# A change to a kernel

A Trainium2 kernel in raw Bass. Each change is traced through the code before it is run; then its result is given, and at the end why.

## The inputs

From the reference program:

~~~python
D_MODEL = 1024
BATCH = 1
SEQ = 256
DEPTH = 2
D_MIX = D_MODEL
HEAD_DIM = 64
A_HEADS = 6
A_DIM = A_HEADS * HEAD_DIM
IDX_HEADS = 4
IDX_DIM = 64
TOPK_MAX = 256
Q_BLOCK = 128
B_HEADS = 6
B_DK = 64
B_DV = 64
B_DIM = B_HEADS * B_DV
HGRN_CHUNK = 64
C_GROUPS = 4
C_DIM = D_MIX - A_DIM - B_DIM
C_GROUP_DIM = C_DIM // C_GROUPS
C_CHUNK = 128
ROPE_THETA = 10000.0
F_DENSE = 2816
N_EXPERTS = 8
TOP_K = 2
F_EXPERT = 3584
N_DENSE = (DEPTH + 1) // 2
N_MOE = DEPTH // 2
EPS = 1e-6
IN_WIDTHS = (A_DIM, HEAD_DIM, HEAD_DIM, IDX_HEADS * IDX_DIM, IDX_DIM, IDX_HEADS, B_HEADS * B_DK, B_HEADS * B_DK, B_HEADS * B_DV, B_HEADS * B_DV, 2 * C_DIM)
IN_DIM = sum(IN_WIDTHS)
N_HEADS = 16
HEAD_DIM_2 = D_MODEL // N_HEADS
HD = N_HEADS * HEAD_DIM_2
ROT_DIM = HEAD_DIM_2 // 4
ROPE_THETA_2 = 500000.0
N_KV_GROUPS = 2
HEADS_PER_GROUP = N_HEADS // N_KV_GROUPS
CMP_LEN = 32
CMP_STRIDE = 16
CMP_HIDDEN = 256
SLC_LEN = 64
SLC_TOPK = 16
WIN = 512
D_FF = 2816
CONV_W = 3
RMS_EPS = 1e-6
def setup_inputs(seed=0):
    out = dict(first_inputs(seed))
    for name, value in second_inputs(seed + 1).items():
        if name != "x":
            out[name + "_2"] = value
    return out
def setup_inputs(seed=0):
    import zlib
    import numpy as np
    out = dict(_drawn_inputs(seed))
    spreads = {}
    factors = {'hgrn_out_norm': 5.776,
     'gmlp_vnorm_g': 6.969,
     'gmlp_vnorm_b': 5.397,
     'gmlp_b_s': 8.0,
     'a_norm_2': 4.771,
     'a_b_f_2': 2.905,
     'a_q_gain_2': 8.0,
     'a_k_gain_2': 7.431,
     'kv_norm_2': 8.0,
     'kc_pe_2': 8.0,
     'vc_pe_2': 62.87,
     'kc_gain_2': 22.422,
     'ks_gain_2': 8.0,
     'kw_gain_2': 8.0,
     'b_norm_2': 8.0,
     'b_b_gate_2': 47.689,
     'b_q_gain_2': 8.0,
     'f_norm_2': 2.732,
     'f_conv_b_2': 5.722}
    for name, (base, spread) in spreads.items():
        noise = np.random.default_rng([zlib.crc32(name.encode()), seed]).standard_normal(out[name].shape)
        drawn = base * np.exp(spread * noise) if base else spread * noise
        out[name] = __import__('jax').numpy.asarray(drawn.astype(out[name].dtype))
    for name, factor in factors.items():
        out[name] = (out[name] * factor).astype(out[name].dtype)
    return out
~~~

## The kernel

This version passes the check below. Parts that the changes do not touch are left out, as marked.

~~~python
from contextlib import ExitStack, contextmanager
import numpy as np
import concourse.bass as bass
from concourse import mybir
F32 = mybir.dt.float32
F32R = mybir.dt.float32r
I32 = mybir.dt.int32
U32 = mybir.dt.uint32
ALU = mybir.AluOpType
ACT = mybir.ActivationFunctionType
AX = mybir.AxisListType
P = 128
D = 1024
KC = D // P
T = 256
TB = T // P
HD = 64
# ... lines 18 to 29 left out
FA_DIM = 3 * D + HEADS2
# ... lines 31 to 34 left out
FG = 512
NT = FG // P
DG = 256
RAW = 6
HI = 4
SLOT = 2048
LEVELS = 7
AQ, AK, AV, IQ, IK, IW, BQ, BF, BI, BG, CU = 0, 384, 448, 512, 768, 832, 836, 1220, 1604, 1988, 2372
C_ID = 0
# ... lines 44 to 85 left out
        self.parts, self.nth, self.first, self.last, self._at = [], [], [], [], []
# ... lines 87 to 113 left out
    def got(self, sem, k=1):
        self.waited[sem] = self.waited.get(sem, 0) + k
        return self._value(self.waited[sem], sem)
    def sent(self, sem, k=1):
        self.signalled[sem] = self.signalled.get(sem, 0) + k
        return self._value(self.signalled[sem], sem)
    @contextmanager
    def loop(self, n, rates):
        before = (dict(self.waited), dict(self.signalled))
# ... lines 123 to 131 left out
def build(nc, a, consts, out):
    with ExitStack() as ctx:
        def semaphore(name):
            return ctx.enter_context(nc.semaphore(name))
# ... lines 136 to 157 left out
        overflow_pass, main_pass = Routed("over"), Routed("main")
        raw_full = [semaphore(f"raw_full{r}") for r in range(RAW)]
# ... lines 160 to 168 stand in the diff
        conv_free = semaphore("conv_free")
        cmp_free = semaphore("cmp_free")
        w_used = semaphore("w_used")
# ... lines 172 to 188 left out
        act_hi = semaphore("act_hi")
# ... lines 190 to 197 stand in the diff
        lb_ln = semaphore("lb_ln")
# ... lines 199 to 225 left out
        lin_evac = semaphore("lin_evac")
        rows_ready = semaphore("rows_ready")
# ... lines 228 to 235 left out
        cond_cols = semaphore("cond_cols")
# ... lines 237 to 257 left out
        dve_step = semaphore("dve_step")
# ... lines 259 to 273 stand in the diff
        ld_ws = semaphore("ld_ws")
        def sb(name, shape, dt=F32):
            return ctx.enter_context(nc.sbuf_tensor(name, shape, dt))
        with nc.sbuf_tensor("raw", [P, RAW, SLOT], F32) as raw:
            pass
        w_lo = sb("w_lo", [P, RAW, SLOT], F32R)
# ... lines 280 to 286 stand in the diff
        X = sb("X", [P, TB, D])
        with nc.sbuf_tensor("Z", [P, TB * FA_DIM], F32) as Zf:
            pass
        Z_lo = sb("Z_lo", [P, TB * FA_DIM], F32R)
        with nc.sbuf_tensor("mix", [P, TB, D], F32) as mix:
# ... lines 292 to 296 left out
        with nc.sbuf_tensor("arena", [P, 11520], F32) as arena:
            pass
        arena_r = sb("arena_r", [P, 11520], F32R)
        ps = ctx.enter_context(nc.psum_tensor("ps", [P, 8, 512], F32))
        ident = const[:, C_ID:C_ID + P]
# ... lines 302 to 305 left out
        H = Zf[:, 2048:4096].rearrange("p (b n) -> p b n", b=TB)
        H_lo = Z_lo[:, 2048:4096].rearrange("p (b n) -> p b n", b=TB)
        gain = Zf[:, 4096:5120]
# ... lines 309 to 319 left out
        sm = Cut(small)
        sumsq = sm(2)
        rstd = sm(2)
# ... lines 323 to 347 left out
        iw_half = sm(8, b=2)
        fa_logf = sm(32, b=2)
# ... lines 350 to 355 stand in the diff
# ... lines 356 to 426 left out
# ... lines 427 to 433 stand in the diff
# ... lines 434 to 481 left out
        def rows(w, c0, nk, f0, nf):
            return w[c0 * P:(c0 + nk) * P, f0:f0 + nf].rearrange("(k p) f -> p k f", p=P)
        def linear_slots(w, n):
            got = []
            for f0 in range(0, n, FG):
                nf = min(FG, n - f0)
                nk = KC if nf <= FG // 2 else KC // 2
                got += [(nk, nf, rows(w, c, nk, f0, nf)) for c in range(0, KC, nk)]
            return got
        block = ctx.enter_context(nc.Block())
# ... lines 492 to 505 stand in the diff
            s["kv"] = linear_slots(a["kv_w_2"], KV_DIM)
# ... lines 507 to 509 left out
            s["nsa_in"] = linear_slots(a["b_w_in_2"][0], NSA_DIM)
            s["nsa_out"] = linear_slots(a["b_w_out_2"][0], D)
# ... lines 512 to 518 stand in the diff
# ... lines 519 to 521 left out
        def gate_slot(g):
            return max(0, 3 * g - 1)
        LEN, BASE = [], {}
        for name in ORDER:
# ... lines 526 to 530 left out
            else:
# ... lines 532 to 541 stand in the diff
            got, sent = counts.got, counts.sent
            n = 0
            def load(src, nk, nf):
                nonlocal n
                r = n % RAW
                if n >= RAW:
                    sp.wait_ge(w_used, n - RAW + 1)
                dst = raw[:, r, 0:nk * nf].rearrange("p (k f) -> p k f", k=nk)
                sp.dma_start(dst, src).then_inc(raw_full[r], 16)
                n += 1
            def dense(wg, wu, wd):
                def down(g):
                    load(rows(wd, 2 * g, 2, 0, D), 2, D)
                for g in range(N_GROUPS):
                    load(rows(wg, 0, KC, g * DG, DG), KC, DG)
                    load(rows(wu, 0, KC, g * DG, DG), KC, DG)
                    if g:
                        down(g - 1)
                down(N_GROUPS - 1)
# ... lines 561 to 605 left out
            sp.dma_start(out[0].rearrange("(b p) n -> p b n", p=P), X[:, :, :]).then_inc(stored, 16)
            sp.wait_ge(stored, 16)
        @block.gpsimd
        def _(pool):
            counts = Counts(pool)
            got, sent = counts.got, counts.sent
            def load(dst, src, sem, **how):
# ... lines 613 to 624 stand in the diff
            load(posi[:, 2:4], a["positions_2"][0].rearrange("(b p) -> p b", p=P), ld_late,
                 allow_slow_non_contiguous=True)
            ends = a["positions_2"][0].rearrange("(n s) -> n s", s=16)[1:1 + N_CMP, 15:16]
            load(posi[0:N_CMP, 4:5], ends, ld_late, allow_slow_non_contiguous=True)
            load(router, a["moe_w_router"][0].rearrange("(c p) e -> p c e", p=P), ld_first)
# ... lines 630 to 658 stand in the diff
                load(dst, a[name][0].partition_broadcast(P), ld_lp)
# ... lines 660 to 679 left out
        def _(act):
# ... lines 681 to 695 left out
            def upto(k):
                while n[0] <= min(k, stop[0] - 1):
                    split()
            def linear(name):
                upto(BASE[name] + len(SL[name]) - 1 + HI - 1)
# ... lines 701 to 745 left out
            def to_columns(first=0, bank=0):
                for k in range(first // 2, 4):
                    c = max(first, 2 * k)
                    act.wait_ge(tr_psum, got(tr_psum))
                    act.activation(xT_hi[:, c:2 * k + 2, :],
                                   ps[:, bank + k, :].rearrange("p (k t) -> p k t", k=2)[:, c - 2 * k:2, :],
                                   ACT.Copy).then_inc(xT_hi_ready, 1)
            def square_sums(src):
                for b in range(TB):
                    act.wait_ge(x_ready, got(x_ready))
                    act.activation(H[:, b, :], src[:, b, :], ACT.Square, accum_out=sumsq[:, b:b + 1]).then_inc(sumsq_ready, 1)
            def root(x, times=1):
                for _ in range(times):
                    act.wait_ge(root_in, got(root_in))
                    act.activation(x, x, ACT.Sqrt).then_inc(root_out, 1)
            def norm(bank=0):
                square_sums(X)
                root(rstd)
                to_columns(bank=bank)
# ... lines 765 to 811 left out
            def dense(name, conv):
                for g in range(N_GROUPS):
# ... lines 814 to 816 left out
                    if conv:
                        act.wait_ge(conv_done, got(conv_done))
                        gate = cgate[:, h:h + 512]
                    else:
# ... lines 821 to 826 stand in the diff
                        act.wait_ge(w_used, BASE[name] + gate_slot(g - 1) + 3)
# ... lines 828 to 835 stand in the diff
# ... lines 836 to 839 left out
            def second_sines():
                act.wait_ge(angles_ready, got(angles_ready))
                for s in (sin2, cos2):
# ... lines 843 to 878 stand in the diff
# ... lines 879 to 893 left out
                if l:
                    log_of_sigmoid(h_t1)
                copy_heads(headsT.rearrange("p n t -> p (n t)"), [(4, 512), (5, 512), (6, 512), (7, 256)], P)
                act.wait_ge(w_used, base + len(SL[f"in{l}"]))
# ... lines 898 to 904 stand in the diff
# ... lines 905 to 911 left out
# ... lines 912 to 924 stand in the diff
                    act.activation(H_hi[:, :, :], H[:, :, :], ACT.Copy).then_inc(rows_high, 1)
# ... lines 926 to 947 left out
            log_of_sigmoid(stat_b)
            for i in range(2):
                upto(BASE["fa_in"] + 8 + 4 * i)
                act.wait_ge(lin_evac, 24 + 3 + 2 * i)
                x = zrows(FA_DIM)[:, :, i * D:(i + 1) * D]
                act.activation(head_sq, x, ACT.Square).then_inc(head_squares, 1)
                upto(BASE["fa_in"] + 10 + 2 * i)
                root(stat_a)
# ... lines 956 to 959 left out
            def conv_layer(name):
                act.wait_ge(conv_tr, got(conv_tr))
                act.activation(convT, ps[:, 7, 0:176], ACT.Copy).then_inc(conv_sb, 1)
# ... lines 963 to 1000 left out
        def _(pe):
# ... lines 1002 to 1010 left out
            def three(out_, lh, ll, rh, rl, start, stop):
# ... lines 1012 to 1018 stand in the diff
                while i < len(slots):
                    nk, nf, _ = slots[i]
                    per = KC // nk
                    if gi >= 2:
                        pe.wait_ge(lin_evac, got(lin_evac))
                    for part in range(per):
# ... lines 1025 to 1037 stand in the diff
                    if gi in between:
                        between[gi]()
# ... lines 1040 to 1062 stand in the diff
            due = []
            def columns(c):
# ... lines 1065 to 1071 stand in the diff
                    for k in range(first // 2, 4):
                        for c in range(max(first, 2 * k), 2 * k + 2):
                            last = pe.transpose(ps[:, bank + k, (c % 2) * T + b * P:(c % 2) * T + (b + 1) * P],
# ... lines 1075 to 1082 stand in the diff
                def transposed(i):
# ... lines 1084 to 1140 left out
                if rows_made is not None:
                    pe.wait_ge(lin_evac, rows_made)
                for k in range(n + 4):
# ... lines 1144 to 1146 left out
                        scores(k)
# ... lines 1148 to 1154 stand in the diff
                        for c in range(KC):
# ... lines 1156 to 1159 left out
                    last.then_inc(w_used, 1)
                def down(g):
# ... lines 1162 to 1171 left out
                    last.then_inc(w_used, 1)
# ... lines 1173 to 1178 stand in the diff
            def experts(to):
# ... lines 1180 to 1258 left out
            pe.wait_ge(ld_ident, 16)
            pe.wait_ge(cond_silu, got(cond_silu))
            pe.transpose(ps[:, 7, 0:KC], cond_rows, ident[0:KC, 0:KC]).then_inc(cond_tr, 1)
# ... lines 1262 to 1272 stand in the diff
                    for i, col in enumerate([AQ, AQ + P, AQ + 2 * P, None, IQ, IQ + P, None]):
                        for b in range(TB):
# ... lines 1275 to 1281 stand in the diff
                    for h in range(IDX_HEADS):
                        last = pe.matmul(ps[:, 4 + 2 * b + h % 2, (h // 2) * 256:(h // 2) * 256 + W],
                                         of_head(headsT, h)[:, 4 + h // 2, b * P:(b + 1) * P],
# ... lines 1285 to 1293 stand in the diff
                     [lambda c: z[:, c, AV:AV + HD]], None)
# ... lines 1295 to 1343 left out
                for h in range(B_HEADS):
# ... lines 1345 to 1347 left out
# ... lines 1348 to 1354 stand in the diff
                pe.transpose(ps[:, 1, 0:4], bs_rows, ident[0:4, 0:4]).then_inc(ws_tr, 1)
# ... lines 1356 to 1362 left out
# ... lines 1363 to 1373 stand in the diff
                        for x in (xT_hi, xT_lo):
# ... lines 1375 to 1509 left out
        def _(dve):
# ... lines 1511 to 1523 left out
            def upto(k):
                while n[0] <= min(k, stop[0] - 1):
                    split()
            def step(ins):
                ins.then_inc(dve_step, 1)
                dve.wait_ge(dve_step, sent(dve_step))
            def tt(o, x, y, op):
                step(dve.tensor_tensor(o, x, y, op))
# ... lines 1532 to 1536 left out
            def stt(o, x, s, y, op0, op1):
                step(dve.scalar_tensor_tensor(o, x, s, y, op0, op1))
# ... lines 1539 to 1553 left out
            def to_columns(first=0, bank=0):
                for k in range(first // 2, 4):
                    c = max(first, 2 * k)
                    dve.wait_ge(xT_hi_ready, got(xT_hi_ready))
                    dve.tensor_tensor(xT_lo[:, c:2 * k + 2, :],
                                      ps[:, bank + k, :].rearrange("p (k t) -> p k t", k=2)[:, c - 2 * k:2, :],
                                      xT_hi[:, c:2 * k + 2, :].bitcast(F32), ALU.subtract).then_inc(xT_ready, 1)
# ... lines 1561 to 1568 left out
            def inv_rms():
                dve.wait_ge(sumsq_ready, got(sumsq_ready, 2))
                inv_root(rstd, sumsq, D)
            def gain_loaded():
                gains[0] += 16
                dve.wait_ge(ld_gain, gains[0])
            def scale_with_gain():
                gain_loaded()
                stt(mod[:, 1, :], mod[:, 1, :], 1.0, gain, ALU.add, ALU.mult)
            def norm_rows(adaptive):
                scale = mod[:, 1, :] if adaptive else gain
                for b in range(TB):
                    last = dve.scalar_tensor_tensor(H[:, b, :], X[:, b, :], rstd[:, b:b + 1], scale, ALU.mult, ALU.mult)
                    if adaptive:
                        step(last)
                        last = dve.tensor_tensor(H[:, b, :], H[:, b, :], mod[:, 0, :], ALU.add)
                    last.then_inc(rows_ready, 1)
                    dve.wait_ge(rows_ready, sent(rows_ready))
            def norm():
                inv_rms()
                gain_loaded()
                norm_rows(False)
                to_columns(bank=4)
# ... lines 1592 to 1595 left out
                def evac(gi, bank, f, nf):
                    step(dve.tensor_copy(z[:, 0, f:f + nf], ps[:, bank, 0:nf]))
                    dve.tensor_copy(z[:, 1, f:f + nf], ps[:, bank + 1, 0:nf]).then_inc(lin_evac, 1)
                    dve.wait_ge(lin_evac, sent(lin_evac))
                return evac
            def into_residual(gate):
                def evac(gi, bank, f, nf):
# ... lines 1603 to 1613 left out
# ... lines 1614 to 1657 stand in the diff
                step(dve.tensor_copy(posf[:, 0:2], posi[:, 0:2]))
                for b in range(TB):
                    angles(posf[:, b:b + 1], const[:, C_INV1:C_INV1 + 32], 32, sin1[:, b, :], cos1[:, b, :])
                beat().then_inc(angles_ready, 1)
# ... lines 1662 to 1672 left out
            def beat():
                return dve.tensor_copy(tick[:, 1:2], tick[:, 0:1])
# ... lines 1675 to 1747 left out
            def dense(name, conv):
                for g in range(N_GROUPS):
# ... lines 1750 to 1769 left out
                    else:
                        upto(k + 1 + 2)
# ... lines 1772 to 1785 stand in the diff
                iota = const[:, C_IOTA:C_IOTA + P]
                def product(k):
                    dve.wait_ge(w_used, k + 1)
# ... lines 1789 to 1856 left out
            def add_gated(of):
                for b in range(TB):
                    tt(acc[:, b, :].rearrange("p (k n) -> p k n", k=2), of(b),
                       mod[:, 2, :].rearrange("p (k n) -> p k n", k=2), ALU.mult)
# ... lines 1861 to 1873 stand in the diff
                z = zrows(IN_DIM)
# ... lines 1875 to 2003 left out
                dve.tensor_tensor(V, V, vn_b.unsqueeze(1).to_broadcast([P, TB, C_DIM]), ALU.add).then_inc(v_normed, 1)
                dve.wait_ge(v_normed, sent(v_normed))
                dve.wait_ge(ld_ws, 32 * (l + 1))
                dve.tensor_tensor(ws, ws, const[:, C_M01:C_M01 + P].unsqueeze(1).to_broadcast([P, 4, P]), ALU.mult).then_inc(ws_masked, 1)
                dve.wait_ge(ws_masked, sent(ws_masked))
# ... lines 2009 to 2016 stand in the diff
# ... lines 2017 to 2026 left out
                dve.tensor_tensor(mix[:, :, 2 * BD:D], g_t, z[:, :, CU:CU + C_DIM], ALU.mult).then_inc(rows_ready, 1)
                dve.wait_ge(rows_ready, sent(rows_ready))
                beat().then_inc(lp_free, 1)
                dve.wait_ge(lp_free, sent(lp_free))
                beat().then_inc(gain_free, 1)
                dve.wait_ge(gain_free, sent(gain_free))
# ... lines 2033 to 2057 stand in the diff
                    stop[0] = ROUTED + EARLY_LO
                    dve.wait_ge(rows_high, 1)
                    dve.tensor_tensor(H_lo[:, :, :], H[:, :, :], H_hi[:, :, :].bitcast(F32), ALU.subtract).then_inc(rows_low, 1)
# ... lines 2061 to 2100 left out
                    with dve.Else():
                        for sem, total, more in ((w_lo_ready, ROUTED + EARLY_LO - len(WHOLE), MOE_SLOTS), (dve_step, made, added)):
                            dve.wait_ge(sem, total)
                            dve.sem_inc(sem, more)
# ... lines 2105 to 2110 stand in the diff
            dve.wait_ge(ld_gain, gains[0])
# ... lines 2112 to 2115 left out
            beat().then_inc(gain_free, 1)
# ... lines 2117 to 2318 left out
~~~

## The check

Each version is built for the chip and then run in the instruction-level simulator with its race detector on. The run must end, and the outputs must be finite and agree with the reference within bounds. A version can fail by a data race, a semaphore race, a deadlock, NaN or inf, wrong values, a read of memory that it has not written, or a refusal by the build. The simulator fills memory that was never written with NaN and refuses most reads of bytes that still belong to an earlier tile.

## Change 1, to the kernel above

~~~diff
--- before.py
+++ after.py
@@ -160,9 +160,11 @@
         w_lo_ready = semaphore("w_lo_ready")
         result = semaphore("result")
         gain_free = semaphore("gain_free")
-        bias_taken = semaphore("bias_taken")
-        own_gate_taken = semaphore("own_gate_taken")
-        bias_free = semaphore("bias_free")
+        vec_rows = semaphore("vec_rows")
+        vec_wide = semaphore("vec_wide")
+        vec_made = semaphore("vec_made")
+        vec_clear = semaphore("vec_clear")
+        ld_bias = [semaphore(f"ld_bias{i}") for i in range(2)]
         lp_free = semaphore("lp_free")
         lb_free = semaphore("lb_free")
         ws_free = semaphore("ws_free")
@@ -190,8 +192,6 @@
         angles_ready = semaphore("angles_ready")
         sines = semaphore("sines")
         cond_silu = semaphore("cond_silu")
-        cond_ready = semaphore("cond_ready")
-        cond_hi = semaphore("cond_hi")
         lb_diff = semaphore("lb_diff")
         lb_exp = semaphore("lb_exp")
         lb_sum = semaphore("lb_sum")
@@ -259,15 +259,12 @@
         stored = semaphore("stored")
         ld_first = semaphore("ld_first")
         ld_late = semaphore("ld_late")
-        ada_sums = semaphore("ada_sums")
-        cond_wide_ready = semaphore("cond_wide_ready")
         ld_cond = semaphore("ld_cond")
         ld_ident = semaphore("ld_ident")
         ld_const = semaphore("ld_const")
         ld_conv = semaphore("ld_conv")
         ld_cmp = semaphore("ld_cmp")
         ld_gain = semaphore("ld_gain")
-        ld_mod = semaphore("ld_mod")
         ld_x = semaphore("ld_x")
         ld_lb = semaphore("ld_lb")
         ld_lp = semaphore("ld_lp")
@@ -280,7 +277,7 @@
         w_hi = sb("w_hi", [P, HI, SLOT], F32R)
         xT_hi = sb("xT_hi", [P, KC, T], F32R)
         xT_lo = sb("xT_lo", [P, KC, T], F32R)
-        with nc.sbuf_tensor("cond_wide", [P, KC, P], F32) as cond_wide, nc.sbuf_tensor("gate_sums", [P, D], F32) as gate_sums:
+        with nc.sbuf_tensor("vec", [P, 2, FG], F32) as vec:
             pass
         aT_hi = sb("aT_hi", [P, NT, T], F32R)
         aT_lo = sb("aT_lo", [P, NT, T], F32R)
@@ -350,6 +347,7 @@
         fa_c = sm(32, b=2)
         bsT = sm(4)
         condT = sm(8)
+        two_rows = sm(1)
         ar = Cut(arena)
         mod = ar(3 * D, m=3)
         a1 = ar.at
@@ -427,7 +425,6 @@
         zn = Zf[:, TB * KV_DIM:TB * (KV_DIM + NSA_DIM)].rearrange("p (b n) -> p b n", b=TB)
         gain_n = Zf[:, 5120:6144]
         logits_of = arena[0:N_EXPERTS, 7424:7424 + T]
-        bias_late = arena[:, 8448:8448 + 3 * D]
         blk_hl = [[x[:, 2 * i:2 * i + 2, :].rearrange("p a t -> p (a t)")[:, 0:480] for x in (aT_hi, aT_lo)]
                   for i in range(2)]
         def pairs_of(bank):
@@ -492,14 +489,10 @@
         def linears():
             s = {}
             for l in range(2):
-                for half in range(2):
-                    s[f"ada{l}{half}"] = linear_slots(a["w_ada"][l, :, half * 3 * D:(half + 1) * 3 * D], 3 * D)
+                for v in range(6):
+                    s[f"ada{l}{v}"] = [(2, D, rows(a["w_ada"][l], 2 * q, 2, v * D, D)) for q in range(KC // 2)]
                 s[f"in{l}"] = linear_slots(a["w_in"][l], IN_DIM)
                 s[f"out{l}"] = linear_slots(a["w_out"][l], D)
-                s[f"own{l}"] = s[f"ada{l}0"][8:]
-                s[f"ada{l}0"] = s[f"ada{l}0"][:8]
-                s[f"gate{l}"] = s[f"ada{l}1"][10:]
-                s[f"ada{l}1"] = s[f"ada{l}1"][:10]
             s["fa_in"] = linear_slots(a["a_w_in_2"][0], FA_DIM)
             s["fa_in"] = s["fa_in"][-1:] + s["fa_in"][:-1]
             s["fa_out"] = linear_slots(a["a_w_out_2"][0], D)
@@ -512,7 +505,8 @@
             return s
         SL = linears()
         N_GROUPS = F_DENSE // DG
-        ORDER = ["ada00", "own0", "in0", "ada01", "out0", "gate0", "ffn0", "ada10", "own1", "in1", "ada11", "out1", "gate1", "over", "moe",
+        ORDER = ["ada01", "ada00", "in0", "ada02", "ada04", "ada03", "ada05", "out0", "ada11", "ffn0", "ada10", "in1",
+                 "ada12", "ada14", "ada13", "ada15", "out1", "over", "moe",
                  "fa_in", "fa_out", "conv0", "kv", "nsa_in", "kc", "vc", "nsa_out", "conv1"]
         E_GROUPS = F_EXPERT // FG
         GROUPS = [(e, g) for e in range(N_EXPERTS) for g in range(E_GROUPS)]
@@ -532,10 +526,12 @@
                 LEN += [SLOT] * (3 * N_GROUPS)
         ROUTED = BASE["over"]
         EARLY, EARLY_HI, EARLY_LO = RAW, HI, 2
-        WHOLE = [BASE[name] + i for name in ("own0", "ada01", "gate0", "own1", "ada11", "gate1") for i in range(len(SL[name]))]
-        WHOLE_BANKS = [0, 1, 2, 3, 4, 7]
-        def whole_slot(l, i):
-            return BASE[f"ada{l}1"] + i if i < 10 else BASE[f"gate{l}"] + i - 10
+        VECTORS = [name for name in ORDER if name.startswith("ada")]
+        WHOLE = [BASE[name] + i for name in VECTORS for i in range(len(SL[name]))]
+        VEC_BANK = [0, 1, 0, 1, 0, 4, 5, 0, 0, 1, 0, 4]
+        WIDE_BANK = [4, 2, 2, 2, 2, 6, 4, 2, 2, 2, 2, 6]
+        def vec_used(i):
+            return BASE[VECTORS[i]] + len(SL[VECTORS[i]])
         @block.sync
         def _(sp):
             counts = Counts(sp)
@@ -613,12 +609,17 @@
                 pool.dma_start(dst, src, **how).then_inc(sem, 16)
             load(cond_rows, a["c"][0].rearrange("(k p) -> k p", p=P), ld_cond)
             load(ident, consts[:, C_ID:C_ID + P], ld_ident)
+            def bias_rows(i):
+                l, v = int(VECTORS[i][3]), int(VECTORS[i][4])
+                load(vec[32:P:64, i % 2, :], a["b_ada"][l, v * D:(v + 1) * D].rearrange("(s f) -> s f", s=2), ld_bias[i % 2])
+            pool.wait_ge(vec_clear, 1)
+            bias_rows(0)
+            bias_rows(1)
+            pool.wait_ge(raw_full[1], 16)
+            load(X[:, :, :], a["x"][0].rearrange("(b p) n -> p b n", p=P), ld_x)
             pool.wait_ge(raw_full[3], 16)
-            load(arena[:, 0:3 * D], a["b_ada"][0, 0:3 * D].partition_broadcast(P), ld_mod)
-            load(X[:, :, :], a["x"][0].rearrange("(b p) n -> p b n", p=P), ld_x)
+            load(gain, a["g_norm_mix"][0].partition_broadcast(P), ld_gain)
             pool.wait_ge(raw_full[1], 32)
-            load(gain, a["g_norm_mix"][0].partition_broadcast(P), ld_gain)
-            pool.wait_ge(raw_full[5], 32)
             load(const[:, P:C_END], consts[:, P:C_END], ld_const)
             load(posi[:, 0:2], a["positions"][0].rearrange("(b p) -> p b", p=P), ld_first,
                  allow_slow_non_contiguous=True)
@@ -630,29 +631,29 @@
             def gain_row(src):
                 pool.wait_ge(gain_free, got(gain_free))
                 load(gain, src.partition_broadcast(P), ld_gain)
-            def ada_bias(l, half):
-                if half == 0:
-                    pool.wait_ge(bias_taken, got(bias_taken))
-                else:
-                    pool.wait_ge(bias_free, got(bias_free))
-                load(bias_late, a["b_ada"][l, half * 3 * D:(half + 1) * 3 * D].partition_broadcast(P),
-                     ld_mod)
+            def next_bias(i):
+                pool.wait_ge(vec_wide, i - 1)
+                bias_rows(i)
             for l in range(2):
                 if l:
                     gain_row(a["g_norm_mix"][l])
-                    ada_bias(l, 0)
                     pool.wait_ge(lp_free, got(lp_free))
                 load(onorm, a["hgrn_out_norm"][l].partition_broadcast(P), ld_lp)
                 load(vn_g, a["gmlp_vnorm_g"][l].partition_broadcast(P), ld_lp)
                 load(vn_b, a["gmlp_vnorm_b"][l].partition_broadcast(P), ld_lp)
                 if l:
+                    pool.wait_ge(w_used, BASE["ffn0"] + 3 * N_GROUPS)
+                    next_bias(7)
                     pool.wait_ge(lb_free, got(lb_free))
                     load(lb_rows, a["hgrn_lb_logits"].partition_broadcast(P), ld_lb)
+                for i in range(6 * l + 2, 6 * l + 6):
+                    next_bias(i)
                 pool.wait_ge(ws_free, got(ws_free))
                 load(ws, a["gmlp_w_s"][l].rearrange("g t s -> t g s"), ld_ws)
                 load(bs_rows, a["gmlp_b_s"][l], ld_ws)
-                ada_bias(l, 1)
                 gain_row(a["g_norm_ffn"][l])
+                if l == 0:
+                    next_bias(6)
             gain_row(a["g_final"])
             pool.wait_ge(lp_free, got(lp_free))
             for dst, name in ((qg, "a_q_gain_2"), (kg, "a_k_gain_2"), (bf_b, "a_b_f_2")):
@@ -821,6 +822,8 @@
                         act.wait_ge(w_used, k + 1)
                         gate = ps[:, g % 2 * 2, :]
                     act.activation(act_g[:, h:h + 512], gate, ACT.Silu).then_inc(silu_done, 1)
+                    if name == "ffn0" and g == 0:
+                        vec_over_rows(6)
                     if name == "ffn0" and g == 4:
                         second_sines()
                     if g >= 2:
@@ -828,8 +831,6 @@
                     act.wait_ge(act_prod, got(act_prod))
                     act.activation(aT_hi[:, h // T:h // T + 2, :], act_f[:, h:h + 512].rearrange("p (j t) -> p j t", j=2),
                                    ACT.Copy).then_inc(act_hi, 1)
-                if name == "ffn0":
-                    cond_columns()
                 upto(BASE[name] + 3 * N_GROUPS - 1 + HI - 1)
             def rotary_sines():
                 act.wait_ge(angles_ready, got(angles_ready))
@@ -843,36 +844,34 @@
                     act.activation(s, s, ACT.Sin).then_inc(sines, 1)
                 for s in (sinc, cosc):
                     act.activation(s[0:N_CMP, :], s[0:N_CMP, :], ACT.Sin).then_inc(sines, 1)
-            def cond_columns():
-                act.wait_ge(cond_ready, got(cond_ready))
-                act.activation(xT_hi[:, 0:4, :].rearrange("p a (b m) -> p (a b) m", b=2),
-                                         condT.unsqueeze(2).to_broadcast([P, KC, P]), ACT.Copy).then_inc(cond_hi, 1)
-            def conditioned(name):
-                upto(BASE[name] + 4)
-                act.activation(cond_wide[:, :, :], condT.unsqueeze(2).to_broadcast([P, KC, P]),
-                               ACT.Copy).then_inc(cond_wide_ready, 1)
-                upto(BASE[name] + 6)
+            def vec_row(i):
+                act.wait_ge(w_used, vec_used(i))
+                act.wait_ge(ld_bias[i % 2], 16 * (i // 2 + 1))
+                for s in range(2):
+                    last = act.activation(vec[64 * s:64 * s + 32, i % 2, :], ps[64 * s:64 * s + 32, VEC_BANK[i], :], ACT.Copy)
+                last.then_inc(vec_rows, 1)
+            def vec_over_rows(i):
+                act.wait_ge(vec_wide, i + 1)
+                w = WIDE_BANK[i]
+                v = int(VECTORS[i][4]) % 3
+                act.activation(mod[:, v, :].rearrange("p (k n) -> p k n", k=2), ps[:, w:w + 2, :],
+                               ACT.Copy).then_inc(vec_made, 1)
+            def conditioned(l):
+                if l == 0:
+                    act.wait_ge(vec_clear, 1)
+                    vec_row(0)
                 square_sums(X)
-                upto(BASE[name] + 7)
                 root(rstd)
-                linear(name)
-                upto(BASE["in" + name[3]])
+                vec_row(6 * l + 1)
+                upto(BASE[f"in{l}"])
                 to_columns(bank=4)
-            def whole_sums(l, groups):
-                for g in groups:
-                    act.wait_ge(w_used, whole_slot(l, 2 * g + 1) + 1)
-                    dst = gate_sums[:, 512 * g - 2048:512 * g - 1536] if g >= 4 else arena[:, 512 * g:512 * g + 512]
-                    act.activation(dst, ps[:, WHOLE_BANKS[g], :], ACT.Copy).then_inc(ada_sums, 1)
             def log_of_sigmoid(t):
                 act.wait_ge(lf_abs, got(lf_abs))
                 act.activation(t, t, ACT.Exp, scale=-1.0).then_inc(lf_exp, 1)
                 act.wait_ge(lf_exp, sent(lf_exp))
                 act.activation(t, t, ACT.Ln, bias=ones[:, 0:1]).then_inc(lf_ln, 1)
             for l in range(2):
-                if l == 0:
-                    upto(0)
-                    cond_columns()
-                conditioned(f"ada{l}0")
+                conditioned(l)
                 z = zrows(IN_DIM)
                 base = BASE[f"in{l}"]
                 upto(base + 5)
@@ -898,7 +897,13 @@
                 act.wait_ge(lin_evac, 10 + 12 * l)
                 act.activation(z[:, :, BG:BG + BD], z[:, :, BG:BG + BD], ACT.Silu).then_inc(gate_silu, 1)
                 act.activation(z[:, :, CU:CU + 2 * C_DIM], z[:, :, CU:CU + 2 * C_DIM], ACT.Gelu).then_inc(gelu_uv, 1)
-                whole_sums(l, range(4))
+                first = 6 * l + 2
+                vec_row(first)
+                vec_row(first + 1)
+                vec_over_rows(first)
+                vec_row(first + 2)
+                vec_over_rows(first + 1)
+                vec_over_rows(first + 2)
                 attend(dsa[l], att_bufs, att_T, dsa_places)
                 act.wait_ge(rec_tr, got(rec_tr))
                 act.activation(h_QK, ps[:, 5:8, :].rearrange("p k n -> p (k n)"), ACT.Copy).then_inc(rec_cols, 1)
@@ -912,13 +917,18 @@
                 act.activation(wsT.rearrange("p g n -> p (g n)"), ps[:, 0, :], ACT.Copy).then_inc(ws_sb, 1)
                 act.activation(bsT, ps[:, 1, 0:4], ACT.Copy).then_inc(ws_sb, 1)
                 root(stat_a[:, 0:12])
-                whole_sums(l, [4])
+                vec_row(6 * l + 5)
                 upto(BASE[f"out{l}"] + 1)
                 to_columns(3, bank=4)
                 linear(f"out{l}")
-                norm()
-                whole_sums(l, [5])
+                square_sums(X)
+                root(rstd)
+                vec_over_rows(6 * l + 5)
                 if l == 0:
+                    upto(BASE["ffn0"])
+                to_columns()
+                if l == 0:
+                    vec_row(6)
                     dense("ffn0", False)
                 else:
                     stop[0] = ROUTED + EARLY_HI
@@ -1012,7 +1022,7 @@
                 pe.matmul(out_, lh, rh, start=start, stop=False)
                 pe.matmul(out_, lh, rl, start=False, stop=False)
                 return pe.matmul(out_, ll, rh, start=False, stop=stop)
-            def linear(name, blocks=TB, cond=False, between={}):
+            def linear(name, blocks=TB, between={}):
                 f = gi = 0
                 slots = SL[name]
                 i = 0
@@ -1025,13 +1035,9 @@
                         hi, lo = slot(nk)
                         for k in range(nk):
                             c = part * nk + k
-                            if not cond:
-                                columns(c)
+                            columns(c)
                             for b in range(blocks):
-                                if cond:
-                                    xh, xl = (x[:, c // 2, c % 2 * P:c % 2 * P + P] for x in (xT_hi, xT_lo))
-                                else:
-                                    xh, xl = (x[:, c, b * P:(b + 1) * P] for x in (xT_hi, xT_lo))
+                                xh, xl = (x[:, c, b * P:(b + 1) * P] for x in (xT_hi, xT_lo))
                                 last = three(ps[:, 2 * (gi % 2) + b, 0:nf], xh, xl, hi[:, k, :], lo[:, k, :],
                                              c == 0, c == KC - 1)
                         last.then_inc(w_used, 1)
@@ -1040,23 +1046,27 @@
                     i += per
                     gi += 1
                 got(lin_evac, min(2, gi))
-            def whole(l, slots):
-                for i in slots:
-                    assert n[0] == whole_slot(l, i)
-                    whole_part(i, WHOLE_BANKS[i // 2])
-            def own_gate(l, slots):
-                for i in slots:
-                    assert n[0] == BASE[f"own{l}"] + i
-                    whole_part(i, 3 - i // 2)
-            def whole_part(i, bank):
+            def vector(i):
+                out_ = ps[:, VEC_BANK[i], :]
+                for q in range(KC // 2):
                     k = n[0]
+                    assert k == BASE[VECTORS[i]] + q
                     pe.wait_ge(raw_full[k % RAW], 16 * (k // RAW + 1))
                     n[0] += 1
-                    for c in range(4):
-                        last = pe.matmul(ps[:, bank, :], cond_wide[:, i % 2 * 4 + c, :],
-                                         raw[:, k % RAW, c * FG:(c + 1) * FG], start=i % 2 == 0 and c == 0,
-                                         stop=i % 2 == 1 and c == 3)
+                    w = raw[:, k % RAW, :].rearrange("p (c s f) -> p c s f", c=2, s=2)
+                    for c in range(2):
+                        for s in range(2):
+                            last = pe.matmul(out_[HD * s:HD * s + HD, :],
+                                             condT[:, 2 * q + c:2 * q + c + 1].to_broadcast([P, HD]), w[:, c, s, :],
+                                             start=q == 0 and c == 0, stop=q == KC // 2 - 1 and c == 1)
                     last.then_inc(w_used, 1)
+            def over_rows(i):
+                pe.wait_ge(vec_rows, i + 1)
+                for s in range(2):
+                    rows_ = slice(HD * s, HD * s + HD)
+                    last = pe.matmul(ps[:, WIDE_BANK[i] + s, :], two_rows[rows_, :].to_broadcast([HD, P]),
+                                     vec[rows_, i % 2, :], start=True, stop=True)
+                last.then_inc(vec_wide, 1)
             def turns(n_, bank):
                 for _ in range(n_):
                     pe.matmul(ps[:, bank, :], ident, const[:, 0:FG], start=True, stop=True)
@@ -1065,7 +1075,7 @@
                 while due and due[0] <= c // 2:
                     pe.wait_ge(xT_ready, got(xT_ready))
                     due.pop(0)
-            def to_columns(src, first=0, bank=0, blocks=True, beside=None):
+            def to_columns(src, first=0, bank=0, blocks=True):
                 for b in range(TB):
                     if b == 0 or blocks:
                         pe.wait_ge(rows_ready, got(rows_ready))
@@ -1075,8 +1085,6 @@
                                                 src[:, b, c * P:(c + 1) * P], ident)
                         if b == TB - 1:
                             last.then_inc(tr_psum, 1)
-                if beside:
-                    beside()
                 assert not due
                 due.extend(range(first // 2, 4))
             def attend(at, bufs, Ts, ops, rows_made=None):
@@ -1148,7 +1156,7 @@
                     if 0 <= k - 4 < n and at.parts[k - 4][0] != "heads":
                         sums(k - 4)
                 pe.wait_ge(att_taken, at.outs(n - 1))
-            def dense():
+            def dense(first=None):
                 def hidden(g, m):
                     hi, lo = slot(KC)
                     for j in range(2):
@@ -1173,6 +1181,8 @@
                 for g in range(N_GROUPS):
                     for m in range(2):
                         hidden(g, m)
+                    if g == 0 and first:
+                        first()
                     if g:
                         down(g - 1)
                 down(N_GROUPS - 1)
@@ -1262,11 +1272,13 @@
             for _ in range(8):
                 pe.matmul(ps[:, 6, 0:P], ident, ident, start=True, stop=True)
             for l in range(2):
-                pe.wait_ge(cond_cols, got(cond_cols))
-                linear(f"ada{l}0", 1, True)
-                pe.wait_ge(cond_wide_ready, l + 1)
-                own_gate(l, range(0, 2))
-                to_columns(H, bank=4, beside=lambda: own_gate(l, range(2, 4)))
+                if l == 0:
+                    pe.wait_ge(cond_cols, got(cond_cols))
+                    vector(0)
+                    over_rows(0)
+                vector(6 * l + 1)
+                over_rows(6 * l + 1)
+                to_columns(H, bank=4)
                 z = zrows(IN_DIM)
                 def head_columns():
                     pe.wait_ge(heads_ready, got(heads_ready))
@@ -1275,7 +1287,7 @@
                             x = k_twice[:, i // 4, b].rearrange("p s d -> p (s d)") if col is None else z[:, b, col:col + P]
                             last = pe.transpose(ps[:, 4 + i // 2, (i % 2) * T + b * P:(i % 2) * T + (b + 1) * P], x, ident)
                     last.then_inc(heads_tr, 1)
-                linear(f"in{l}", between={0: lambda: pe.wait_ge(own_gate_taken, 2 * l + 2), 4: head_columns})
+                linear(f"in{l}", between={4: head_columns})
                 pe.wait_ge(heads_sb, got(heads_sb, 4))
                 for b in range(TB):
                     W = (b + 1) * P
@@ -1285,9 +1297,17 @@
                                          of_head(headsT, h)[:, 6, 0:W], start=True, stop=True)
                     last.then_inc(idx_scores, 1)
                 pe.wait_ge(lin_evac, got(lin_evac, 0))
-                whole(l, range(0, 8))
+                first = 6 * l + 2
+                vector(first)
+                vector(first + 1)
+                over_rows(first)
+                vector(first + 2)
+                pe.wait_ge(vec_made, 5 * l + 1)
+                over_rows(first + 1)
+                pe.wait_ge(vec_made, 5 * l + 2)
+                over_rows(first + 2)
                 pe.wait_ge(idx_taken, got(idx_taken))
-                pe.wait_ge(ada_sums, got(ada_sums, 4))
+                pe.wait_ge(vec_made, 5 * l + 3)
                 attend(dsa[l], att_bufs, att_T, [
                     (lambda h, b=b, hb=hb: of_head(headsT, h)[:, 2 * hb + h // 2, b * P:(b + 1) * P],
                      lambda h, b=b: of_head(headsT, h)[:, 3, 0:(b + 1) * P],
@@ -1348,7 +1368,7 @@
                     pe.matmul(ps[:, 7, h * HD:(h + 1) * HD], h_AX[:, (h % 2 * 3 + h // 2) * P:][:, 0:P], v[0], start=True, stop=False)
                     last = pe.matmul(ps[:, 7, h * HD:(h + 1) * HD], A[1], v[1], start=False, stop=True)
                 last.then_inc(o_out, 1)
-                whole(l, range(8, 10))
+                vector(6 * l + 5)
                 pe.wait_ge(ws_masked, got(ws_masked))
                 for g in range(C_GROUPS):
                     pe.transpose(ps[:, 0, g * P:(g + 1) * P], ws[:, g, :], ident)
@@ -1363,11 +1383,12 @@
                 last.then_inc(spatial, 1)
                 to_columns(mix, 3, bank=4, blocks=False)
                 linear(f"out{l}")
-                whole(l, range(10, 12))
-                got(ada_sums, 2)
+                if l == 0:
+                    vector(6)
+                over_rows(6 * l + 5)
                 to_columns(H)
                 if l == 0:
-                    dense()
+                    dense(lambda: over_rows(6))
                 else:
                     for c in range(KC):
                         columns(c)
@@ -1614,44 +1635,27 @@
                     beat().then_inc(lin_evac, 1)
                     dve.wait_ge(lin_evac, sent(lin_evac))
                 return evac
-            mods = [0]
-            def condition():
-                beat().then_inc(cond_ready, 1)
-                dve.wait_ge(cond_ready, sent(cond_ready))
-                upto(0)
-                dve.wait_ge(cond_hi, got(cond_hi))
-                cb = condT.unsqueeze(2).to_broadcast([P, KC, P])
-                dve.tensor_tensor(xT_lo[:, 0:4, :].rearrange("p a (b m) -> p (a b) m", b=2), cb, xT_hi[:, 0:4, :].rearrange("p a (b m) -> p (a b) m", b=2).bitcast(F32), ALU.subtract).then_inc(cond_cols, 1)
-                dve.wait_ge(cond_cols, sent(cond_cols))
-            def ada(name):
-                flat = arena[:, 0:3 * D]
-                bias = flat if name == "ada00" else bias_late
-                def evac(gi, bank, f, nf):
-                    if gi == 0:
-                        mods[0] += 16
-                        dve.wait_ge(ld_mod, mods[0])
-                    dve.tensor_tensor(flat[:, f:f + nf], bias[:, f:f + nf], ps[:, bank, 0:nf], ALU.add).then_inc(lin_evac, 1)
-                    dve.wait_ge(lin_evac, sent(lin_evac))
-                def rows_in_memory():
+            def normed_for_mixers(l):
+                if l == 0:
                     dve.wait_ge(ld_x, 16)
                     beat().then_inc(x_ready, 2)
                     dve.wait_ge(x_ready, sent(x_ready, 2))
-                def rows_of_norm():
-                    scale_with_gain()
-                    norm_rows(True)
-                between = {2: inv_rms, 3: rows_of_norm}
-                if name == "ada00":
-                    between[1] = rows_in_memory
-                linear(name, evac, between, 0)
-                l = int(name[3])
+                inv_rms()
+                if l == 0:
+                    gain_loaded()
+                    dve.wait_ge(vec_wide, 1)
+                    two = [x.rearrange("p (k n) -> p k n", k=2) for x in (mod[:, 1, :], gain)]
+                    stt(two[0], ps[:, WIDE_BANK[0]:WIDE_BANK[0] + 2, :], 1.0, two[1], ALU.add, ALU.mult)
+                shift = WIDE_BANK[6 * l + 1]
+                for b in range(TB):
+                    stt(H[:, b, :], X[:, b, :], rstd[:, b:b + 1], mod[:, 1, :], ALU.mult, ALU.mult)
+                    h = H[:, b, :].rearrange("p (k n) -> p k n", k=2)
+                    if b == 0:
+                        dve.wait_ge(vec_wide, 6 * l + 2)
+                    dve.tensor_tensor(h, h, ps[:, shift:shift + 2, :], ALU.add).then_inc(rows_ready, 1)
+                    dve.wait_ge(rows_ready, sent(rows_ready))
                 upto(BASE[f"in{l}"])
                 to_columns(bank=4)
-                upto(BASE[f"in{l}"] + 1)
-                for i in range(2):
-                    dve.wait_ge(w_used, BASE[f"own{l}"] + 2 * i + 2)
-                    f = 2 * D + 512 * i
-                    dve.tensor_tensor(flat[:, f:f + 512], bias[:, f:f + 512], ps[:, 3 - i, :], ALU.add).then_inc(own_gate_taken, 1)
-                dve.wait_ge(own_gate_taken, 2 * l + 2)
             def first_angles():
                 dve.wait_ge(ld_const, 16)
                 dve.wait_ge(ld_first, 32)
@@ -1772,14 +1776,14 @@
                         dve.wait_ge(w_used, k + 2)
                     if name == "ffn0" and g == 3:
                         second_angles()
+                    if name == "ffn0" and g == 5:
+                        dve.wait_ge(vec_made, 5)
+                        scale_with_gain()
                     dve.wait_ge(silu_done, got(silu_done))
                     dve.tensor_tensor(act_f[:, cols], act_g[:, cols], up, ALU.mult).then_inc(act_prod, 1)
                     dve.wait_ge(act_hi, got(act_hi))
                     dve.tensor_tensor(aT_lo[:, h // T:h // T + 2, :], act_f[:, cols].rearrange("p (j t) -> p j t", j=2),
                                       aT_hi[:, h // T:h // T + 2, :].bitcast(F32), ALU.subtract).then_inc(act_ready, 1)
-                if name == "ffn0":
-                    dve.wait_ge(w_used, BASE[name] + gate_slot(N_GROUPS - 1) + 2)
-                    condition()
                 upto(BASE[name] + 3 * N_GROUPS - 1 + 2)
                 dve.wait_ge(w_used, BASE[name] + 3 * N_GROUPS)
             def experts(to, base):
@@ -1861,13 +1865,14 @@
                     dve.tensor_tensor(X[:, b, :], X[:, b, :], acc[:, b, :], ALU.add).then_inc(x_ready, 1)
                     dve.wait_ge(x_ready, sent(x_ready))
             step(dve.memset(tick, 0.0))
+            dve.memset(vec[:, :, :], 0.0).then_inc(vec_clear, 1)
+            dve.wait_ge(ld_ident, 16)
+            step(dve.tensor_reduce(two_rows, ident[:, 0:P:32], AX.X, ALU.add))
             dve.wait_ge(cond_tr, got(cond_tr))
-            step(dve.tensor_copy(condT, ps[:, 7, 0:KC]))
+            dve.tensor_copy(condT, ps[:, 7, 0:KC]).then_inc(cond_cols, 1)
             lp_loads = 0
             for l in range(2):
-                if l == 0:
-                    condition()
-                ada(f"ada{l}0")
+                normed_for_mixers(l)
                 if l:
                     beat().then_inc(lb_free, 1)
                     dve.wait_ge(lb_free, sent(lb_free))
@@ -2009,8 +2014,6 @@
                 dve.wait_ge(o_out, got(o_out))
                 for b in range(TB):
                     step(dve.tensor_copy(h_O[:, b, :], ps[:, 6 + b, 0:BD]))
-                beat().then_inc(bias_free, 1)
-                dve.wait_ge(bias_free, sent(bias_free))
                 tt(h_sq, h_O, h_O, ALU.mult)
                 step(dve.tensor_reduce(stat_a[:, 0:12], h_sq.rearrange("p b (h d) -> p (b h) d", d=HD), AX.X, ALU.add))
                 inv_root(stat_a[:, 0:12], stat_a[:, 0:12], HD)
@@ -2033,25 +2036,19 @@
                 upto(BASE[f"out{l}"])
                 to_columns(3, bank=4)
                 def shift_and_scale():
-                    mods[0] += 16
-                    dve.wait_ge(ld_mod, mods[0])
-                    dve.wait_ge(ada_sums, 6 * l + 4)
-                    tt(arena[:, 0:2 * D], arena[:, 0:2 * D], bias_late[:, 0:2 * D], ALU.add)
                     scale_with_gain()
                     if l:
                         step(dve.memset(acc, 0.0))
+                dve.wait_ge(vec_made, 5 * l + 3)
                 linear(f"out{l}", into_residual(True), {0: shift_and_scale})
-                if l == 0:
-                    upto(BASE["ffn0"])
                 inv_rms()
                 norm_rows(True)
                 gain_taken()
+                if l == 0:
+                    upto(BASE["ffn0"])
                 to_columns()
                 if l == 0:
                     upto(BASE["ffn0"] + 1)
-                dve.wait_ge(ada_sums, 6 * l + 6)
-                dve.tensor_tensor(mod[:, 2, :], gate_sums[:, :], bias_late[:, 2 * D:3 * D], ALU.add).then_inc(bias_taken, 1)
-                dve.wait_ge(bias_taken, sent(bias_taken))
                 if l == 0:
                     dense("ffn0", False)
                 else:
@@ -2105,6 +2102,7 @@
                             dve.wait_ge(sem, total + more)
                     stop[0] = len(LEN)
                     experts(main_pass, BASE["moe"])
+                dve.wait_ge(vec_made, 5 * l + 4)
                 add_gated(sums if l == 0 else lambda b: acc[:, b, :].rearrange("p (k n) -> p k n", k=2))
             inv_rms()
             gains[0] += 16
~~~

### Trace

1. The hunks, in order.
- Semaphores: `bias_taken`, `own_gate_taken`, `bias_free`, `cond_ready`, `cond_hi`, `ada_sums`, `cond_wide_ready`, `ld_mod` go. `vec_rows`, `vec_wide`, `vec_made`, `vec_clear`, `ld_bias[2]` come.
- SBUF: `cond_wide` and `gate_sums` become `vec` [P,2,512], over the bytes of `aT_hi`. `two_rows = sm(1)` is added and `bias_late` removed.
- Weights: `w_ada` is cut into six vectors a layer, four slots of 2x1024 each. `ORDER`, `WHOLE`, `VEC_BANK` and `WIDE_BANK` are new.
- Pool: bias rows go to partitions 32 and 96 of `vec`; the loads are reordered.
- ACT: `vec_row`, `vec_over_rows` and a new `conditioned`; `cond_columns` and `whole_sums` go.
- PE: `vector` and `over_rows`; `linear` loses `cond`; `dense(first)`.
- DVE: `ada` and `condition` become `normed_for_mixers`; the layer-1 scale moves into ffn0 at g = 5; waits on `vec_made`.

2. Space and slots. `vec` takes 2*512*4 = 4096 bytes, and `aT_hi` takes 4*256*4 = 4096 at the same address, so nothing grows there. `two_rows` takes one column of `small`, whose size is in left-out lines. A vector slot has nk*nf = 2*1024 = 2048 = `SLOT`, and the view `(c s f)` is 2*2*512. This closes as far as printed.

3. Does `vector(0)` compute the right rows? For q = 0..3 and c = 0,1 the column `condT[:, 2q+c]` is broadcast to 64 columns. Outputs go to partitions 0-63 and 64-127 of bank 0. Both halves set `start` at q = 0, c = 0. The Trainium skill's page on PSUM says that the zero region is the bank times the written quadrants, so the second start does not clear the first half's bits. Closed.

4. Does `over_rows` add the bias? `two_rows` sums `ident[:, 0:P:32]`, so it is 1 on partitions 0, 32, 64, 96 and 0 elsewhere. A contraction over 64 partitions gives the vector row plus the bias row. The other rows are zero from `dve.memset(vec[:, :, :], 0.0)`, copies of the sums, or later finite `aT_hi` data, all weighted 0. The two row tiles write different banks, `WIDE_BANK[i] + s`. `two_rows` is made before the `condT` copy that raises `cond_cols`, for which PE waits. Closed.

5. Reuse of `vec`. Bias i waits for `vec_wide >= i - 1`, which is `over_rows(i-2)`, the last reader of that half. ACT waits for `ld_bias[i % 2]` at 16*(i//2+1): i = 0 at 16, i = 4 at 48, i = 11 at 96. For i = 6 the half is `aT_hi[:, 0:2]`; `vec_over_rows(6)` comes on ACT before group 0's write to `aT_hi`. For i = 7 Pool waits for `BASE["ffn0"] + 3 * N_GROUPS`. Closed.

6. Start of layer 0. ACT runs `vec_row(0)` on bank 0 after `w_used >= 4`; PE writes banks 4,5 and raises `vec_wide` to 1. DVE's `stt` reads those with `gain`, one PSUM input only. `vector(1)` uses bank 1 and wide banks 2,3; DVE adds these after `vec_wide >= 2`. PE's transposes into 4..7 wait for `rows_ready`, after the read of 4,5. The second `rows_ready` precedes in0's group 1 on banks 2,3. Closed.

7. What did the removed `ada` linear count? Its evacuation read `...ALU.add).then_inc(lin_evac, 1)`. `s[f"ada{l}0"][:8]` left eight slots of nk = 4, nf = 512, so two per group: four groups, hence four increments of `lin_evac` per layer. The new `normed_for_mixers` raises `rows_ready` and never `lin_evac`. Every absolute wait on `lin_evac` therefore needs checking.

8. The count in layer 0. `IN_DIM` is 2372 + 512 = 2884. `linear_slots` cuts this at `FG` = 512 into 512*5 + 324, six groups. Each group's `evac` raises `lin_evac` once: `dve.tensor_copy(z[:, 1, f:f + nf], ps[:, bank + 1, 0:nf]).then_inc(lin_evac, 1)`. Before the change the value after in0 was 4 + 6 = 10, and out0 with two groups brought it to 12 per layer. After the change it is 6 after in0 and 8 after out0.

9. Who waits on an absolute value? ACT, in the mixers: `act.wait_ge(lin_evac, 10 + 12 * l)`. It is a context line, unchanged. At l = 0 it asks for 10. The old value of 10 matches 4 + 6 exactly, and 12 per layer matches 4 + 6 + 2. The later `act.wait_ge(lin_evac, 24 + 3 + 2 * i)` has the same old total, 24 for two layers, where the new total is 16. PE's waits go through `got` and shrink with the removed groups, so they still agree.

10. Can `lin_evac` reach 10 by another route while ACT waits? The next increments in program order come from `linear(f"out{l}", into_residual(True), ...)`, and that would give only 8. They cannot come first either: after in0 PE runs `vector(2)`, `vector(3)`, then `over_rows(2)`, which executes `pe.wait_ge(vec_rows, i + 1)` with i = 2, so `vec_rows >= 3`. Only ACT raises `vec_rows`, and its third raise is `vec_row(first)`, placed after the `lin_evac` wait. PE stops there. DVE can finish independent mixer work, but `dve.wait_ge(vec_made, 5 * l + 3)` stands before out0, and `vec_made` also comes from ACT behind the same wait. Pool stops at `next_bias(4)`, needing `vec_wide >= 3`. A closed cycle: ACT on DVE's `lin_evac`, DVE and PE on ACT. Could the left-out part of DVE's layer raise `lin_evac` four times? The passing version needed exactly ten from ada and in0, and the printed `evac` lines account for all ten.

11. Remaining places, briefly. `vec_made` runs 1..5 in layer 0 and 6..9 in layer 1, which agrees with 5l+1 to 5l+4. `vector(6)` on bank 5 and `over_rows(5)` on 6,7 follow the column reads, through the `xT_ready` waits in out0. `over_rows(6)` on 4,5 is read by ACT before `act_hi` of group 0, which precedes `down(0)`. Look-ahead after out1 reaches no `over` slot on ACT until `stop[0]` is `ROUTED + EARLY_HI`. No earlier fault is found.

12. Weighing. Nothing printed fails before the mixers of layer 0: the new operands are legal as far as the pages go, and the buffer reuse is ordered. The unchanged literal 10 on `lin_evac`, against a reachable 6, stalls ACT on every schedule, and PE, DVE and Pool then stall behind it. The forecast is a hang in layer 0 after in0. The unseen size of `small` is a lesser doubt.

Verdict before the run: it deadlocks (chance of passing: 3 in 100).

### Result

The version deadlocked.

~~~text
DeadlockException: Deadlock detected!
simulate(): machine quiescent with 55 timeline(s) still parked — deadlock:
  core 0 I-115: parked on SemWait { wait: SyncWait { sync_type: semaphore, id: 155, ant_name: Some("w_used"), wait_mode: sem_ge_imm, wait_value: Some(29), wait_reg: None }, receive_overhead_ns: 0 }
  core 0 I-1874: parked on SemWait { wait: SyncWait { sync_type: semaphore, id: 145, ant_name: Some("vec_wide"), wait_mode: sem_ge_imm, wait_value: Some(3), wait_reg: None }, receive_overhead_ns: 8 }
  core 0 I-2017: parked on SemWait { wait: SyncWait { sync_type: semaphore, id: 208, ant_name: Some("lin_evac"), wait_mode: sem_ge_imm, wait_value: Some(10), wait_reg: None }, receive_overhead_ns: 8 }
  core 0 I-24371: parked on SemWait { wait: SyncWait { sync_type: semaphore, id: 211, ant_name: Some("att_scores"), wait_mode: sem_ge_imm, wait_value: Some(1), wait_reg: None }, receive_overhead_ns: 7 }
[cut]
~~~

## Trying a fix

Steps 7 to 10 found this fault: I-2017 is ACT parked on lin_evac at 10, where in0 alone gives 6; I-1874 is PE's over_rows on vec_wide at 3. The same slip stands in 24 + 3 + 2 * i: two layers now give 16. The message is cut.

~~~diff
--- before.py
+++ after.py
@@ -895,5 +895,5 @@
                 copy_heads(headsT.rearrange("p n t -> p (n t)"), [(4, 512), (5, 512), (6, 512), (7, 256)], P)
                 act.wait_ge(w_used, base + len(SL[f"in{l}"]))
-                act.wait_ge(lin_evac, 10 + 12 * l)
+                act.wait_ge(lin_evac, 6 + 8 * l)
                 act.activation(z[:, :, BG:BG + BD], z[:, :, BG:BG + BD], ACT.Silu).then_inc(gate_silu, 1)
                 act.activation(z[:, :, CU:CU + 2 * C_DIM], z[:, :, CU:CU + 2 * C_DIM], ACT.Gelu).then_inc(gelu_uv, 1)
@@ -959,5 +959,5 @@
             for i in range(2):
                 upto(BASE["fa_in"] + 8 + 4 * i)
-                act.wait_ge(lin_evac, 24 + 3 + 2 * i)
+                act.wait_ge(lin_evac, 16 + 3 + 2 * i)
                 x = zrows(FA_DIM)[:, :, i * D:(i + 1) * D]
                 act.activation(head_sq, x, ACT.Square).then_inc(head_squares, 1)
~~~

Six groups of in0 meet 6, and 8 + 6 meets 14 in layer 1; the third and fifth groups of fa_in meet 19 and 21. In each layer the next increment, from out, follows ACT's vec_made, so it is ordered after the wait. The risks are an absolute count in a left-out line, such as the value passed as rows_made, and a race in the new vector code that the early stop hid. Chance of passing: 72 in 100.

The patched version read memory that it had not written, or went out of bounds.

~~~text
RuntimeError: Attempt to read data for sbuf tensor vec (id: 11) accessed memory that's potentially conflicting with
  - aT_hi (line 273, 
~~~

### A second try, on top of the first

The first fault is gone: no wait is parked, and one that it hid now shows. A read of vec meets bytes that belong to aT_hi. The message, cut, names no instruction. The change laid vec over aT_hi and cleared it once. ffn0 then writes both halves of vec through aT_hi. For i = 7 and 8, vec_row refills only partitions 0-31 and 64-95, and the bias only 32 and 96, while over_rows reads all 128. Step 4 let the rest pass as finite data weighted 0, but the check refuses them. A repair can write all of vec again between ffn0's last down and bias 7 and vec_row(7). DVE already waits for w_used at BASE["ffn0"] + 3 * N_GROUPS, so its memset fits there, and Pool and ACT have to wait for it. In layer 1 over_rows(11) precedes the experts.

~~~diff
--- before.py
+++ after.py
@@ -643,5 +643,5 @@
                 load(vn_b, a["gmlp_vnorm_b"][l].partition_broadcast(P), ld_lp)
                 if l:
-                    pool.wait_ge(w_used, BASE["ffn0"] + 3 * N_GROUPS)
+                    pool.wait_ge(vec_clear, 2)
                     next_bias(7)
                     pool.wait_ge(lb_free, got(lb_free))
@@ -858,6 +858,6 @@
                                ACT.Copy).then_inc(vec_made, 1)
             def conditioned(l):
+                act.wait_ge(vec_clear, l + 1)
                 if l == 0:
-                    act.wait_ge(vec_clear, 1)
                     vec_row(0)
                 square_sums(X)
@@ -2052,4 +2052,5 @@
                 if l == 0:
                     dense("ffn0", False)
+                    dve.memset(vec[:, :, :], 0.0).then_inc(vec_clear, 1)
                 else:
                     stop[0] = ROUTED + EARLY_LO
~~~

The second memset follows PE's last reads of aT_hi through w_used and ACT's writes through act_hi. Bias 7 and vec_row(7) wait for vec_clear at 2, and over_rows follows through vec_rows. The second increment comes after the waits for 1, by way of vec_wide. No cycle arises, since DVE clears before it needs ACT's next work. The risk is an earlier use of aT_hi in left-out mixer lines, or a later hidden fault. Chance of passing: 77 in 100.

The patched version passed the check.

The run confirms both totals and the second clearing together; nothing ran on a chip. The new totals cure the deadlock. The second clearing meets only the check's refusal: stale finite rows weighted 0 added nothing to the sums, so they come out the same without it. Bias 7 now awaits the memset. ACT's `square_sums(X)` in layer 1 already waited for an `x_ready` that DVE raises after that point. The first try misreads I-1874: `pe.wait_ge(vec_rows, i + 1)` is PE's wait, so the one on `vec_wide` is likely Pool's `next_bias(4)`.

## Why change 1 failed

Two rules decide the case. A wait's constant must be reachable by the increments that remain; this comes from the code. Before the change, the four increments of the `ada` linear in each layer made the literals true. A chip would hang too: the Trainium skill's page on hangs names unsatisfiable semaphore waits as a cause.

The second rule is the check's, and holds for most reads: a tensor laid over another's bytes may be read only where it has been written again since the other was last written there. Ordering the accesses does not supply that, and neither does a zero weight. Before the change `vec` did not exist. In layer 0 the first memset covered its rows until ffn0 wrote `aT_hi`.

The trace in hindsight. The forecast was right. Step 9, with the counts of steps 7 and 8 and the closed cycle of step 10, decided it. Step 5 closed layer 1's reuse of `vec` on ordering alone, and step 4 relied on "later finite `aT_hi` data, all weighted 0". That arithmetic holds, but neither step weighed the refusal to read bytes that still belong to an earlier tile, and the second run stopped on it. Step 11's "No earlier fault is found" stands, since this one comes later. The patched version clears `vec` after ffn0 and passes. Step 9 said that PE's waits go through `got`, but `pe.wait_ge(lin_evac, rows_made)` takes a passed value that left-out lines set, so that sentence was not established; the passing run shows no wait stuck there. Step 2's room in `small` rested on left-out lines; the builds and the runs settle it.

To carry over. When a change removes a producer that raised a shared counting semaphore, recount every wait on it that holds a literal total, in each loop trip and after the loop, since counters kept by `got` shrink only when the waiting engine's own calls are removed too, and literals do not. When it lays a buffer over another's bytes, check at each reuse that every row read has been written again, not only that the accesses are ordered.
